# A change to a kernel

A Trainium2 kernel in raw Bass. Each change is traced through the code before it is run; then its result is given, and at the end why.

## The inputs

From the reference program:

~~~python
D_MODEL = 1024
BATCH = 1
SEQ = 256
DEPTH = 1
HEAD_DIM = 64
N_HEADS_NA = 8
N_HEADS_DIL = 8
D_NA = N_HEADS_NA * HEAD_DIM
D_DIL = N_HEADS_DIL * HEAD_DIM
D_MIX = D_NA + D_DIL
GRID_W = 64
NA_ROWS_MAX = 8
NA_COLS = 16
DIL_CONFIGS = ((128, 1), (512, 4), (2048, 16))
Q_BLOCK = 128
PEER_HEADS = 8
PEER_NKEYS = 128
PEER_N = PEER_NKEYS * PEER_NKEYS
PEER_DKEY = 256
PEER_TOPK = 16
PEER_TOKEN_BLOCK = 128
EPS = 1e-6
DEPTH_2 = 2
D_MIX_2 = D_MODEL
GLA_HEADS = 4
GLA_DK = 64
GLA_DV = 128
GLA_WIDTH = GLA_HEADS * GLA_DV
GLA_KEY_WIDTH = GLA_HEADS * GLA_DK
GLA_GATE_RANK = 16
GLA_GATE_TEMP = 16.0
GLA_CHUNK = 64
MLA_HEADS = 4
MLA_NOPE = 128
MLA_ROPE = 64
MLA_QK = MLA_NOPE + MLA_ROPE
MLA_DV = 128
MLA_WIDTH = MLA_HEADS * MLA_DV
MLA_Q_RANK = 256
MLA_KV_RANK = 128
ROPE_THETA = 10000.0
IN_SPLITS = (GLA_KEY_WIDTH, GLA_KEY_WIDTH, GLA_WIDTH, GLA_GATE_RANK, GLA_WIDTH,
             MLA_Q_RANK, MLA_KV_RANK, MLA_ROPE, MLA_WIDTH)
D_IN = sum(IN_SPLITS)
def setup_inputs(seed=0):
    out = dict(first_inputs(seed))
    for name, value in second_inputs(seed + 1).items():
        if name != "x":
            out[name + "_2"] = value
    return out
def setup_inputs(seed=0):
    import zlib
    import numpy as np
    out = dict(_drawn_inputs(seed))
    spreads = {}
    factors = {'norm1_g': 2.939,
     'out_norm_na_g': 3.858,
     'out_norm_dil_g': 3.702,
     'b_gla_gate_2': 8.0,
     'gla_norm_g_2': 4.926,
     'mla_q_norm_g_2': 8.0,
     'mla_kv_norm_g_2': 8.0,
     'q_head_g_2': 8.0,
     'k_head_g_2': 8.0}
    for name, (base, spread) in spreads.items():
        noise = np.random.default_rng([zlib.crc32(name.encode()), seed]).standard_normal(out[name].shape)
        drawn = base * np.exp(spread * noise) if base else spread * noise
        out[name] = __import__('jax').numpy.asarray(drawn.astype(out[name].dtype))
    for name, factor in factors.items():
        out[name] = (out[name] * factor).astype(out[name].dtype)
    return out
~~~

## The kernel

This version passes the check below. Parts that the changes do not touch are left out, as marked.

~~~python
from contextlib import ExitStack
import numpy as np
import concourse.bass as bass
from concourse import mybir
ALU = mybir.AluOpType
ACT = mybir.ActivationFunctionType
F32 = mybir.dt.float32
BF16 = mybir.dt.bfloat16
U32 = mybir.dt.uint32
I32 = mybir.dt.int32
AX = mybir.AxisListType
P = 128
S = 256
NT = S // P
# ... lines 15 to 25 left out
TOPK = 16
SLOTS = PH * TOPK
GROUP = 8
NG = NT * SLOTS // GROUP
DEEP = 8
PIECES = NT * PH // 2
GPP = NG // PIECES
# ... lines 33 to 94 left out
def front_schedule():
# ... lines 96 to 100 left out
    for h in range(NH + 2):
# ... lines 102 to 123 left out
        if h >= NH:
            out.append(("half", 0, h - NH, 0))
    return out + [("half", 1, t, 0) for t in range(NT)]
def y_schedule():
    out = [("ada", 10), ("oT", 1)]
    for t in range(NT):
        out += [("half", ch, t, 1) for ch in range(2)]
# ... lines 131 to 133 left out
def router_schedule():
    return [("q0", 0, 0), ("q0", 0, 1), ("s0", 0), ("q0", 1, 0), ("q0", 1, 1), ("hT", 1), ("s0", 1), ("first", 1), ("pq", 1, 0), ("pq", 1, 1), ("sc", 0, 1), ("pq", 2, 0)]
# ... lines 136 to 138 left out
def mla_schedule():
    return [("ms", 0), ("ms", 1), ("cT2", 0), ("mPT", 0), ("ms", 2), ("ms", 3), ("first half", 0, 0), ("mPT", 1), ("mPV", 0),
            ("first half", 1, 0), ("mPT", 2), ("mPV", 1), ("mPT", 3), ("mPV", 2), ("mPV", 3)]
def plan_banks():
# ... lines 143 to 149 left out
    for job in front_schedule():
# ... lines 151 to 166 left out
        elif kind == "half":
# ... lines 168 to 197 left out
    for t in range(NT):
        for half in range(2):
            b.plan(("h", t, half), (4 if t == 0 else 0) + half)
            b.plan(("peer", t, half), (6 if t == 0 else 2) + half)
# ... lines 202 to 234 left out
    for kind, *rest in mla_schedule():
# ... lines 236 to 242 left out
        elif kind == "first half":
# ... lines 244 to 253 left out
class Chain:
# ... lines 255 to 259 left out
    def wait(self):
        self.eng.wait_ge(self.sem, self.n if self.turn is None else self.turn * self.per + self.n)
    def link(self, ins):
        self.step(ins)
        self.wait()
# ... lines 265 to 269 left out
def program(nc, x, c, ada_w, ada_b, norm1_g, w_in, na_rpb, out_norm_na_g, out_norm_dil_g, w_out, norm2_g,
# ... lines 271 to 274 left out
    with ctx:
# ... lines 276 to 301 left out
        gates = sb("gates", [P, NT * SLOTS])
# ... lines 303 to 354 left out
        def rows_landed(eng, sems, n, b, s, pair=None):
            if pair is None:
                pair = n // 2
            if second(n, b):
                eng.wait_ge(sems[GROUP + s], pair * 16 - 16 * (DEEP // 2 - 1))
            elif isinstance(n, int) and n < DEEP:
                eng.wait_ge(sems[s], 16 * (n + 1))
            else:
                eng.wait_ge(sems[s], pair * 16 + 16 * (DEEP // 2 + 1))
        diag = [modb[:, 4, :].rearrange("p (s m) -> p s m", m=P), region(15200, GROUP, P)]
# ... lines 365 to 440 left out
        act_step, dve_step, pool_step = sem("act_step"), sem("dve_step"), sem("pool_step")
# ... lines 442 to 459 left out
        u_landed = [sem(f"u_landed{i}") for i in range(2 * GROUP)]
        v_landed = [sem(f"v_landed{i}") for i in range(2 * GROUP)]
        u_free = sem("u_free")
        gelu_ready = sem("gelu_ready")
        weights_ready = sem("weights_ready")
        diag_ready = sem("diag_ready")
        v_free = sem("v_free")
# ... lines 467 to 480 left out
        def full(ins, job):
            ins.then_inc(bank_full[banks.jobs[job][0]], 1)
        def await_full(eng, job, l=None):
            b, n = banks.before(job, l)
            eng.wait_ge(bank_full[b], n + 1)
            return bank[b]
        def free(ins, job):
            ins.then_inc(bank_free[banks.jobs[job][0]], 1)
        def drained(eng, job, l=None):
            b, n = banks.before(job, l)
            eng.wait_ge(bank_free[b], n + 1)
# ... lines 492 to 498 left out
        for place, job in ([(i, ("ada", i)) for i in range(4)]
                           + [(0, ("qk", 0, 1)), (1, ("qk", 1, 1)), (2, ("ada", 4)), (3, ("v", 2, 1)), (0, ("qk", 3, 1)),
                              (1, ("ada", 5)), (2, ("ada", 6)), (3, ("qk", 4, 1)), (0, ("ada", 7)), (1, ("v", 5, 1)),
                              (2, ("ada", 8)), (3, ("ada", 9)), (0, ("y", 0, 1)), (1, ("y", 1, 1)), (2, ("ada", 10)),
                              (3, ("ada", 11)), (2, ("first", 1)), (3, ("pq", 1, 1))]):
            w = {"ada": ada_w, "qk": w_in, "v": w_in, "y": w_out, "first": peer_wq, "pq": peer_wq}[job[0]]
            chunk = {"ada": lambda: ADA[job[1]], "first": lambda: 0}.get(job[0], lambda: job[1])()
            W1.append((w, 512 * chunk, job, place))
        W1_PLACE = {job: place for _, _, job, place in W1}
        W1_TURN = {job: sum(e[3] == place for e in W1[:n]) + 1 for n, (_, _, job, place) in enumerate(W1)}
        W1_USES = [sum(e[3] == place for e in W1) for place in range(4)]
        CPL = 8
        def slot512(n):
            return wring[:, n, :].rearrange("p (k m) -> p k m", k=KD)
        def weights1(pe, job):
            pe.wait_ge(w_landed[W1_PLACE[job]], 16 * W1_TURN[job])
            return slot512(W1_PLACE[job])
        DMAS2 = [1, 2, 1, 2, 1, 1, 1, 1]
        def landed2(eng, n, l):
            s = n % 4
            per = 16 * (DMAS2[s] + DMAS2[s + 4])
            here = 16 * sum(DMAS2[j] for j in range(s, n + 1, 4))
            eng.wait_ge(w_landed[s], l * per + 16 * W1_USES[s] + here)
            return wring[:, s, :]
        LAST2 = [("gqk", 1), ("c", 1), ("gv", 1), ("ukv", 1, 1), ("gg", 1), ("mg", 1), ("y2", 0, 1), ("y2", 1, 1)]
        block = ctx.enter_context(nc.Block())
        @block.sync
        def _(sp):
            occupant = {}
            for n, (w, a, job, place) in enumerate(W1):
                if place in occupant:
                    before = occupant[place]
                    if before[0] == "ada":
                        sp.wait_ge(ada_summed, before[1] + 1)
                    else:
                        await_full(sp, before)
                occupant[place] = job
                src, k = chunk_dram(w, 0, a, a + 512), 0
                if n < 4:
                    k = KD // 2
                    sp.dma_start(slot512(place)[:, 0:k, :], src[:, 0:k, :]).then_inc(first_half_landed[n], 16)
                sp.dma_start(slot512(place)[:, k:, :], src[:, k:, :]).then_inc(w_landed[place], 16)
                if job == ("first", 1):
                    for qt in range(NT):
                        await_full(sp, ("O", 1, qt))
                    sp.dma_start(third_queries, chunk_dram(peer_wq, 0, 1024, 1536)).then_inc(queries_landed[2], 16)
            await_full(sp, ("ada", 11))
            sp.wait_ge(rows_ready, 4 * NT)
            sp.dma_start(fourth_queries, chunk_dram(peer_wq, 0, 1536, 2048)).then_inc(queries_landed[3], 16)
            def layer_chunk(n, l):
                dst, s = wring[:, n % 4, :], w_landed[n % 4]
                if n == 3:
                    sp.dma_start(dst[:, 0:1536].rearrange("p (k m) -> p k m", k=2),
                                 w_uq_2[l].rearrange("(k p) n -> p k n", p=P)).then_inc(s, 16)
                    sp.dma_start(dst[:, 1536:2560], w_ukv_2[l]).then_inc(s, 16)
                elif n == 1:
                    d = dst.rearrange("p (k m) -> p k m", k=KD)
                    sp.dma_start(d[:, :, 0:LR], chunk_dram(w_in_2, l, O_LR, O_LR + LR)).then_inc(s, 16)
                    sp.dma_start(d[:, :, LR:LR + CW], chunk_dram(w_in_2, l, O_C, O_C + CW)).then_inc(s, 16)
                else:
                    w, a = {0: (w_in_2, 0), 2: (w_in_2, O_V), 4: (w_in_2, O_GG), 5: (w_in_2, O_MG),
                            6: (w_out_2, 0), 7: (w_out_2, 512)}[n]
                    sp.dma_start(dst.rearrange("p (k m) -> p k m", k=KD), chunk_dram(w, l, a, a + 512)).then_inc(s, 16)
            sp.wait_ge(u_free, NG * GROUP)
# ... lines 563 to 569 stand in the diff
                    await_full(sp, LAST2[n - 4], l)
                    layer_chunk(n, l)
                for n in range(4):
                    await_full(sp, LAST2[n + 4], l)
                    layer_chunk(n, l + 1)
            for n in range(4, CPL):
                await_full(sp, LAST2[n - 4], LAYERS - 1)
                layer_chunk(n, LAYERS - 1)
            sp.wait_ge(x_ready, NT * (3 + LAYERS) - 1)
            sp.dma_start(out[0, 0:P, :], xrow[:, 0, :]).then_inc(out_done, 16)
            sp.wait_ge(last_half_left, 1)
            sp.dma_start(out[0, P:S, 0:512], xrow[:, 1, 0:512]).then_inc(out_done, 16)
            sp.wait_ge(x_ready, NT * (3 + LAYERS))
            sp.dma_start(out[0, P:S, 512:1024], xrow[:, 1, 512:1024]).then_inc(out_done, 16)
            sp.wait_ge(out_done, 48)
        @block.gpsimd
        def _(pool):
            chain = Chain(pool, pool_step)
            chain.step(pool.memset(minus_half, -0.5))
            chain.link(pool.memset(modb[:, 2:6, :].rearrange("p a b -> p (a b)"), 0.0))
            pool.dma_start(modb[0:1, 2:6, :].rearrange("p a b -> p (a b)"), ada_b[:, 2 * D:6 * D]).then_inc(adab_landed, 16)
            pool.wait_ge(ang_ready, 1)
            pool.wait_ge(rstd_ready, 1)
            for t in range(NT):
                for g in range(2):
                    drained(pool, ("xT", t, g))
            for r in range(ROWS):
                pb, qt = 64 * (1 - r % 2), r // 2
                for kr in range(ROWS):
                    src = bass.AP(na_rpb.tensor, (kr - r + 7) * RPB_C - 48, [[1, 64], [RPB_R * RPB_C, 8], [1, 64]])
                    pool.dma_start(na_raw[qt][pb:pb + 64, :, kr * GRID_W:(kr + 1) * GRID_W], src).then_inc(rpb_landed, 16)
            await_full(pool, ("v", 2, 0))
            pool.dma_start(bias[:, 8:16, :, :].rearrange("p h t s -> p (h t s)"), dil_bias_const).then_inc(dil_landed, 16)
            await_full(pool, ("PT", 0))
            pool.dma_start(gains[:, 0, :], final_g.partition_broadcast(P)).then_inc(fing_landed, 16)
            pool.dma_start(gains[:, 2, 0:512], out_norm_na_g[0].partition_broadcast(P)).then_inc(gains_landed, 16)
            pool.dma_start(gains[:, 2, 512:1024], out_norm_dil_g[0].partition_broadcast(P)).then_inc(gains_landed, 16)
            pool.dma_start(gains[:, 1, :], norm2_g[0].partition_broadcast(P)).then_inc(gains_landed, 16)
            pool.dma_start(skrow[:, :, :], peer_subkeys[0].rearrange("s n d -> n s d")).then_inc(sk_landed, 16)
            def load_gains(l):
                at = 0
                for g, n in ((norm_g_2, 1024), (gla_norm_g_2, 128), (mla_q_norm_g_2, 256), (mla_kv_norm_g_2, 128),
                             (q_head_g_2, QK), (k_head_g_2, QK)):
                    pool.dma_start(gains2[:, at:at + n], g[l].partition_broadcast(P)).then_inc(gains2_landed, 16)
                    at += n
                pool.dma_start(bgate, b_gla_gate_2[l].rearrange("(a p) -> p a", p=P), allow_slow_non_contiguous=True).then_inc(gains2_landed, 16)
                pool.dma_start(up[0:LR, :, :], w_gla_gate_up_2[l].rearrange("k (a m) -> k a m", a=2)).then_inc(gains2_landed, 16)
            def gather(dst, table, index, landed):
                wait_alone(pool)
                pool.indirect_dma_start(dst, None, table, bass.IndirectOffsetOnAxis(index, 0)).then_inc(landed, 16)
            def u_rows(n, s, first=False):
                if n == DEEP:
                    if s == 0:
                        await_full(pool, ("sc", 1, 3))
                elif not first:
                    pool.wait_ge(u_free, (n - (1 if n < DEEP else 2)) * GROUP + s + 1)
                i = n * GROUP + s
                gather(u_place(n, n, s), peer_u[0], ids[:, i:i + 1], u_landed[s + GROUP * second(n, n)])
            def v_rows(n, s):
                if 0 < n < DEEP or n > DEEP:
                    pool.wait_ge(v_free, (n - (1 if n < DEEP else 2)) * GROUP + s + 1)
                elif n == 0 and s % (GROUP // 2) == 0:
                    await_full(pool, ("first", 1) if s == 0 else ("pq", 1, 1))
                i = n * GROUP + s
                gather(v_place(n, n, s), peer_v[0], ids[:, i:i + 1], v_landed[s + GROUP * second(n, n)])
            def piece(k):
                for n in range(k * GPP, (k + 1) * GPP):
# ... lines 637 to 641 left out
                    if ahead < NG and ahead % GPP == 0:
                        pool.wait_ge(ids_ready, ahead // GPP + 1)
                    for s in range(GROUP):
                        if ahead < NG:
                            u_rows(ahead, s)
                        v_rows(n, s)
            def inverse_rms(n, *norms):
# ... lines 649 to 652 left out
                chain.wait()
# ... lines 654 to 656 left out
                chain.wait()
# ... lines 658 to 665 left out
            for s in range(GROUP):
                if s % (GROUP // 2) == 0:
                    await_full(pool, ("y", s // (GROUP // 2), 1))
                u_rows(0, s, first=True)
# ... lines 670 to 684 left out
        def _(act):
# ... lines 686 to 782 left out
            def rows_to_psum(t):
                act.wait_ge(rows_ready, 3 * NT + t + 1)
                for half in range(2):
                    pb = claim(act, ("h", t, half))
                    full(act.activation(pb[:, :], hrow[:, t, half * 512:(half + 1) * 512], ACT.Copy), ("h", t, half))
# ... lines 788 to 797 left out
            def gelu(n, b):
                act.wait_ge(u_free, (n + 1) * GROUP)
                act.activation(g8[:, b, :], a8[:, b, :], ACT.Gelu).then_inc(gelu_ready, 1)
            def diagonals(n, b, first=False):
                act.wait_ge(weights_ready, n + 1)
                for s in range(GROUP):
                    if not first:
                        act.wait_ge(v_free, (n - 2) * GROUP + s + 1)
# ... lines 806 to 810 left out
            def evac_queries(job):
                pb = await_full(act, job)
                if job[0] == "first":
# ... lines 814 to 823 left out
            for job in router_schedule():
# ... lines 825 to 832 left out
                elif job[0] == "s0":
                    h = job[1]
                    pb = await_full(act, ("s0", h))
                    free(act.activation(scores[:, 0, 2 * h:2 * h + 2, :].rearrange("p a b -> p (a b)"), pb[:, 0:2 * P], ACT.Copy),
                         ("s0", h))
                elif job == ("pq", 2, 0):
                    gelu(0, 0)
                    diagonals(0, 0, first=True)
# ... lines 841 to 843 left out
                if job == ("s0", 1):
# ... lines 845 to 847 left out
            def piece(k, first=False, last=False, finish=False, early=None):
                for b in range(GPP):
                    if not (first and b == 0):
                        gelu(k * GPP + b, b % 2)
                        diagonals(k * GPP + b, b % 2, first and b < 2)
# ... lines 853 to 860 left out
                    if b == (1 if first else 0) and not last:
# ... lines 862 to 870 left out
            piece(0, first=True, early=0)
# ... lines 872 to 881 left out
            def layer(l, last=False):
# ... lines 883 to 897 left out
                chain.wait()
# ... lines 899 to 912 left out
                chain.wait()
# ... lines 914 to 925 left out
                for t in range(NT):
# ... lines 927 to 945 left out
                    for h in range(MH):
                        i = 8 + 4 * t + h
                        if h == 0:
                            chain.wait()
                        chain.step(act.activation(ssh[:, i:i + 1], ssh[:, i:i + 1], ACT.Identity, bias=ssh[:, 16 + t:17 + t]))
                chain.wait()
# ... lines 952 to 965 left out
                chain.wait()
# ... lines 967 to 997 left out
        def _(pe):
            def transpose_tile(kind, t, rows_before, l=None):
                pe.wait_ge(rows_ready, rows_before + t + 1)
                for g in range(2):
# ... lines 1002 to 1005 left out
                    full(last, (kind, t, g))
            def tile_products(kind, jobs, w, t, l=None, first=0):
                for g in range(2):
                    drained(pe, (kind, t, g), l)
                for j, job in enumerate(jobs, first):
# ... lines 1011 to 1016 left out
                    if t == NT - 1:
                        full(last, job)
            def rows_product(job, w, n, t, l=None, k0=0, wcol=0):
# ... lines 1020 to 1022 left out
                full(last, job)
            def columns_block(job, w, j, i, modulated=False):
# ... lines 1025 to 1030 left out
                if i == 1:
                    full(last, job)
# ... lines 1033 to 1035 left out
            def ada(i):
                pe.wait_ge(ada_summed, i + 1)
                pb = claim(pe, ("ada", i))
                full(pe.matmul(pb[:, :], ones, ada_sum[i % 3], start=True, stop=True), ("ada", i))
# ... lines 1040 to 1042 left out
            full(pe.transpose(pb[:, 0:24], vec_rows[:, :], ident[0:24, 0:24]), ("cols",))
            def first_columns(i):
                pe.wait_ge(ada_summed, i + 1)
                pb = claim(pe, ("adac", i // 2)) if i % 2 == 0 else bank[banks.jobs[("adac", i // 2)][0]]
                for j in range(4):
                    a = 4 * (i % 2) + j
                    for part in range(2):
                        last = pe.matmul(pb[:, a:a + 1], first_sums[:, i, part, j * P:(j + 1) * P], ones[:, 0:1],
                                         start=part == 0, stop=part == 1)
                if i % 2 == 1:
                    full(last, ("adac", i // 2))
# ... lines 1054 to 1059 left out
            def output_half(ch, t, half):
                if ch == 0:
                    drained(pe, ("oT", t, half))
                y = ("y", ch, t)
                w = weights1(pe, ("y", ch, 1))
                pb = claim(pe, y) if half == 0 else bank[banks.jobs[y][0]]
                for k in range(4 * half, 4 * half + 4):
                    last = pe.matmul(pb[:, :], hT[:, k, t * P:(t + 1) * P], w[:, k, :], start=k == 0, stop=k == KD - 1)
                if half == 1:
                    full(last, y)
            def scores_of_pair(h):
# ... lines 1071 to 1076 left out
                for qt in range(NT):
                    for odd in range(2):
# ... lines 1079 to 1081 left out
                        if qt == NT - 1:
                            full(last, ("S", h + odd))
            def transpose_probs(h):
# ... lines 1085 to 1090 left out
                full(last, ("PT", h))
            def times_v(h):
# ... lines 1093 to 1097 left out
                for qt in range(NT):
# ... lines 1099 to 1103 left out
                    if i == 7:
                        full(last, ("O", g, qt))
                if i < 7:
                    last.then_inc(pv_done, 1)
            def transpose_heads(g):
                for t in range(NT):
# ... lines 1110 to 1114 left out
                    full(last, ("oT", t, g))
            for job in front_schedule():
# ... lines 1117 to 1141 left out
                elif kind == "half":
                    output_half(i, job[2], 0)
            def transpose_subkeys():
# ... lines 1145 to 1148 left out
                full(last, ("skT",))
# ... lines 1150 to 1158 left out
            def head_queries(h, i):
                w = weights1(pe, ("first", 1))
                if h == 0 and i == 0:
                    for g in range(2):
                        drained(pe, ("hT", 0, g))
                pb = claim(pe, ("q0", h)) if i == 0 else bank[banks.jobs[("q0", h)][0]]
                a = (2 * h + i) * P
                for k in range(KD):
                    last = pe.matmul(pb[:, i * P:(i + 1) * P], w[:, k, a:a + P], hT[:, k, 0:P], start=k == 0, stop=k == KD - 1)
                if i == 1:
                    full(last, ("q0", h))
            def head_scores(h):
                drained(pe, ("skT",))
                drained(pe, ("q0", h))
                pb = claim(pe, ("s0", h))
                for i in range(2):
                    last = pe.matmul(pb[:, i * P:(i + 1) * P], pqT[:, 2 * h + i, 0:P], skT[:, i, :], start=True, stop=True)
                full(last, ("s0", h))
            def first_queries(t):
                w = weights1(pe, ("first", 1))
                for g in range(2):
                    drained(pe, ("hT", t, g))
                pb = claim(pe, ("first", t))
                for i in range(4):
                    for k in range(KD):
                        last = pe.matmul(pb[:, i * P:(i + 1) * P], w[:, k, i * P:(i + 1) * P], hT[:, k, t * P:(t + 1) * P],
                                         start=k == 0, stop=k == KD - 1)
                full(last, ("first", t))
            def queries(job):
                _, ch, j = job
                if ch == 1:
                    w = weights1(pe, ("pq", 1, 1))
                else:
                    pe.wait_ge(queries_landed[ch], 16)
                    w = third_queries if ch == 2 else fourth_queries
                columns_product(job, w, j)
            def score_keys(job):
                _, t, g = job
                drained(pe, ("skT",))
                if g == 0:
                    drained(pe, ("first", t))
                else:
                    drained(pe, ("pq", g, 0))
                    drained(pe, ("pq", g, 1))
                pb = claim(pe, job)
                for j in range(4):
                    i = 4 * g + j
                    last = pe.matmul(pb[:, j * P:(j + 1) * P], pqT[:, i, t * P:(t + 1) * P], skT[:, i % 2, :],
                                     start=True, stop=True)
                full(last, job)
            def router_step(job):
                if job[0] == "sc":
                    score_keys(job)
                else:
                    queries(job)
            transpose_tile("hT", 0, 3 * NT)
            for job in router_schedule():
                if job[0] == "q0":
                    head_queries(job[1], job[2])
                elif job[0] == "s0":
                    head_scores(job[1])
                elif job[0] == "first":
                    first_queries(job[1])
                elif job[0] == "hT":
# ... lines 1223 to 1237 stand in the diff
                    pe.wait_ge(zeros_set, 1)
                for half in range(2):
                    pb = claim(pe, ("peer", t, half))
                    pe.matmul(pb[:, :], zeros, hrow[:, t, half * 512:(half + 1) * 512], start=True, stop=False,
                              skip_group_check=True)
                if t == 0:
                    for n, jobs in enumerate(late_router()):
                        peer_group(n, n % 2, t)
                        for job in jobs:
                            router_step(job)
                    for n in range(len(late_router()), DEEP):
                        peer_group(n, n % 2, t)
                with pe.Fori(max(t * NG // 4, DEEP // 2), (t + 1) * NG // 4 - t) as m:
                    for b in range(2):
                        peer_group(m * 2 + b, b, t, m)
# ... lines 1253 to 1260 stand in the diff
            def layer(l, final):
                def w512(n):
                    return landed2(pe, n, l).rearrange("p (k m) -> p k m", k=KD)
                def rows_part(job, w, n, t, k0, k1, wcol=0):
                    pb = claim(pe, job, l) if k0 == 0 else bank[banks.jobs[job][0]]
                    for k in range(k0, k1):
                        last = pe.matmul(pb[:, 0:n], hT[:, k, t * P:(t + 1) * P], w[:, k, wcol:wcol + n],
                                         start=k == 0, stop=k == KD - 1)
                    if k1 == KD:
                        full(last, job)
                gqk = [("gqk", j) for j in range(2)]
                tile_products("zT", gqk, w512(0), 0, l)
                w = w512(1)
                rows_part(("c", 0), w, LR + CW, 0, 0, 4)
                transpose_tile("zT", 1, l * (2 * NT) + 4 * NT, l)
                rows_part(("c", 0), w, LR + CW, 0, 4, KD)
                tile_products("zT", gqk, w512(0), 1, l)
                rows_part(("c", 1), w, LR + CW, 1, 0, KD)
                w_v = w512(2)
                rows_part(("gv", 0), w_v, 512, 0, 0, 6)
                for t in range(NT):
                    pe.wait_ge(dve_to_pe, l * 8 + 1 + t)
                    pb = claim(pe, ("cT", t), l)
                    for j in range(3):
                        pe.transpose(pb[:, j * P:(j + 1) * P], crow[:, t, j * P:(j + 1) * P], ident)
                    full(pe.transpose(pb[0:LR, 384:512], lr_row[:, t, :], ident), ("cT", t))
                rows_part(("gv", 0), w_v, 512, 0, 6, KD)
                for t in range(NT):
                    drained(pe, ("cT", t), l)
                pe.wait_ge(gains2_landed, l * 128 + 128)
                pb = claim(pe, ("gl",), l)
                for a in range(2):
                    last = pe.matmul(pb[:, a * S:(a + 1) * S], up[0:LR, a, :], lrT[0:LR, :], start=True, stop=True)
                full(last, ("gl",))
                w = landed2(pe, 3, l)
                wq_, wkv = w[:, 0:1536].rearrange("p (k m) -> p k m", k=2), w[:, 1536:2560]
                for t in range(NT):
                    for hp in range(2):
                        pb = claim(pe, ("uq", t, hp), l)
                        for k in range(2):
                            last = pe.matmul(pb[:, 0:2 * QK], cqT[:, k, t * P:(t + 1) * P], wq_[:, k, hp * 2 * QK:(hp + 1) * 2 * QK],
                                             start=k == 0, stop=k == 1)
                        full(last, ("uq", t, hp))
                        pb = claim(pe, ("ukv", t, hp), l)
                        full(pe.matmul(pb[:, :], cqT[:, 2, t * P:(t + 1) * P], wkv[:, hp * 512:(hp + 1) * 512],
                                       start=True, stop=True), ("ukv", t, hp))
                rows_part(("gv", 1), w_v, 512, 1, 0, KD)
                pe.wait_ge(dve_to_pe, l * 8 + 3)
                pb = claim(pe, ("keT",), l)
                for t in range(NT):
                    for a in range(2):
                        i = 2 * t + a
                        last = pe.transpose(pb[:, i * P:(i + 1) * P], ke[:, a, t * P:(t + 1) * P], ident)
                full(last, ("keT",))
                pbs = [claim(pe, ("A", odd), l) for odd in range(2)]
                for t in range(NT):
                    for a in range(2):
                        i = 2 * t + a
                        for odd in range(2):
                            rows = slice(GDK * odd, GDK * odd + GDK)
                            last = pe.matmul(pbs[odd][:, i * P:(i + 1) * P], ki[rows, a, t * P:(t + 1) * P],
                                             gqT[rows, a, t * P:(t + 1) * P], start=True, stop=True)
                            if i == 2 * NT - 1:
                                full(last, ("A", odd))
# ... lines 1325 to 1329 left out
                for chunks in ((0, 1), (2,)):
                    pbs = {i: claim(pe, ("U", i), l) for i in chunks}
                    for h in range(GH):
                        p0, a = GDK * (h % 2), h // 2
                        for i in chunks:
# ... lines 1335 to 1337 left out
                            if h == GH - 1:
                                full(last, ("U", i))
# ... lines 1340 to 1344 left out
                for t in range(NT):
                    for a in range(2):
                        i = 2 * t + a
                        for odd in range(2):
                            h = 2 * a + odd
                            pe.matmul(pbs[odd][:, i * GDV:(i + 1) * GDV], aT[:, t, h, :], gv[:, t, h * GDV:(h + 1) * GDV],
                                      start=True, stop=False, skip_group_check=True)
                        for cc in range(2):
                            c_ = 2 * t + cc
                            for odd in range(2 if c_ > 0 else 0):
                                rows = slice(GDK * odd, GDK * odd + GDK)
                                last = pe.matmul(pbs[odd][cc * GCH:(cc + 1) * GCH, i * GDV:(i + 1) * GDV],
                                                 gqT[rows, a, c_ * GCH:(c_ + 1) * GCH], state[rows, c_ - 1, a, :],
                                                 start=False, stop=True, skip_group_check=True)
                                if i == 2 * NT - 1 and cc == 1:
                                    full(last, ("go", odd))
                for t in range(NT):
                    pe.wait_ge(dve_to_pe, l * 8 + 4 + t)
                    for kind, src in (("qnT", qrow), ("knT", kvrow)):
# ... lines 1364 to 1366 left out
                        full(last, (kind, t))
                for kind, src in (("qrT", qrr), ("krT", krr)):
# ... lines 1369 to 1373 left out
                    full(last, (kind,))
                rows_part(("mg", 1), w_mg, 512, 1, 0, KD)
                def transpose_context(t, g):
# ... lines 1377 to 1380 left out
                    full(last, ("cT2", t, g))
                def output_part(ch, t, half):
                    if ch == 0:
                        drained(pe, ("cT2", t, half), l)
                    rows_part(("y2", ch, t), w512(6 + ch), 512, t, 4 * half, 4 * half + 4)
                for kind, *rest in mla_schedule():
# ... lines 1387 to 1391 left out
                    elif kind == "first half":
                        output_part(rest[0], rest[1], 0)
                    elif kind == "ms":
# ... lines 1395 to 1400 left out
                        if i % 2 == 0:
                            a = i // 2
                            pbs = [claim(pe, ("ms", i + odd), l) for odd in range(2)]
                            for qt in range(NT):
# ... lines 1405 to 1408 left out
                                for odd in range(2):
# ... lines 1410 to 1412 left out
                                    if qt == NT - 1:
                                        full(last, ("ms", i + odd))
                    elif kind == "mPT":
# ... lines 1416 to 1419 left out
                        full(last, ("mPT", i))
                    else:
                        drained(pe, ("mPT", i), l)
                        for qt in range(NT):
# ... lines 1424 to 1428 left out
                            if i == MH - 1:
                                full(last, ("mo", qt))
# ... lines 1431 to 1446 left out
        def _(dve):
# ... lines 1448 to 1451 left out
            chain.wait()
            chain.link(dve.memset(ones, 1.0))
            dve.sem_inc(consts_set, 1)
            def sum_ada(i, steps=range(KD)):
# ... lines 1456 to 1458 left out
                for k in steps:
# ... lines 1460 to 1463 left out
                    chain.wait()
                    before = modb[:, n // 2, (n % 2) * 512:(n % 2 + 1) * 512] if k == 0 else acc
                    ins = dve.scalar_tensor_tensor(acc, w[:, k, :], csil[:, k:k + 1], before, ALU.mult, ALU.add)
# ... lines 1467 to 1479 left out
            for i in range(4):
# ... lines 1481 to 1493 left out
                chain.wait()
# ... lines 1495 to 1520 left out
            chain.wait()
            for s in range(2):
                chain.step(dve.tensor_scalar(turns[:, :, s, :], ang, 1 / (2 * np.pi), 0.25 * (1 - s), ALU.mult, ALU.add))
            chain.wait()
# ... lines 1525 to 1530 left out
            chain.wait()
# ... lines 1532 to 1536 left out
            def neighbourhood_bias(i):
                qt, part = i // 4, i % 4
                dve.wait_ge(rpb_landed, 16 * ROWS * ROWS)
                chain.step(dve.tensor_tensor(bias[:, 2 * part:2 * part + 2, qt, :], bc(na_window[:, qt, :].unsqueeze(1), 2, S),
                                             na_raw[qt][:, 2 * part:2 * part + 2, :], ALU.subtract))
# ... lines 1542 to 1560 left out
            for job in front_schedule():
# ... lines 1562 to 1564 left out
                elif kind == "S":
                    if h == 0:
                        chain.wait()
# ... lines 1568 to 1581 left out
                    chain.wait()
# ... lines 1583 to 1599 left out
            def add_gated(job, gate, ch, t, ready=None):
# ... lines 1601 to 1604 left out
                ins = dve.tensor_tensor(xrow[:, t, a], xrow[:, t, a], ytmp, ALU.add)
# ... lines 1606 to 1625 left out
            def steps_done():
                chain.wait()
# ... lines 1628 to 1631 left out
            def choose(k, part, h0=0, h1=2, j0=0, j1=TOPK):
                steps_done()
                nh, nj = h1 - h0, j1 - j0
                units = halves[2 * h0:2 * h1] if part < 6 else pairs[h0:h1]
                here = bass.ds(k * 2 * TOPK + h0 * TOPK + j0, nh * TOPK if nh > 1 else nj)
                ab, hits = best_ab[:, h0:h1, :, j0:j1], hit[:, 2 * h0:2 * h1, j0:j1, :]
                hit_rows = [P, 2 * nh, nj, TOPK]
                if part == 0:
                    chain.step(dve.tensor_copy(one_piece[:, 2 * h0:2 * h1, :].rearrange("p a b -> p (a b)"),
                                               scores[:, bass.ds(k, 1), 2 * h0:2 * h1, :].rearrange("p o a b -> p (o a b)")))
                elif part == 6:
                    chain.step(dve.tensor_tensor(cand[:, h0:h1, :].rearrange("p h (a b) -> p h a b", a=TOPK),
                                                 bc(top_v[:, h0:h1, 0, :].unsqueeze(3), nh, TOPK, TOPK),
                                                 bc(top_v[:, h0:h1, 1, :].unsqueeze(2), nh, TOPK, TOPK), ALU.add))
                elif part in (1, 7):
                    for src, v, i in units:
                        chain.step(dve.max(v[:, 0:8], src))
                elif part in (2, 8):
                    for src, v, i in units:
                        chain.step(dve.max_index(i[:, 0:8], v[:, 0:8], src))
                elif part in (3, 9):
                    for src, v, i in units:
                        chain.step(dve.match_replace(src, v[:, 0:8], src, -3.0e38))
                elif part in (4, 10):
                    for src, v, i in units:
                        chain.step(dve.max(v[:, 8:16], src))
                elif part in (5, 11):
                    for src, v, i in units:
                        chain.step(dve.max_index(i[:, 8:16], v[:, 8:16], src))
                elif part == 12:
                    chain.step(dve.tensor_scalar(ab[:, :, 0, :], best_j[:, h0:h1, j0:j1], 4, None, ALU.logical_shift_right))
                    chain.step(dve.tensor_scalar(ab[:, :, 1, :], best_j[:, h0:h1, j0:j1], 15, None, ALU.bitwise_and))
                    chain.step(dve.tensor_tensor(shifted[:, h0:h1, j0:j1], best_v[:, h0:h1, j0:j1],
                                                 bc(best_v[:, h0:h1, 0:1], nh, nj), ALU.subtract))
                    steps_done()
                    if h1 == 2:
                        dve.sem_inc(softmax_shift, 1)
                elif part == 13:
                    chain.step(dve.tensor_tensor(hits, bc(ab.rearrange("p h s k -> p (h s) k").unsqueeze(3), 2 * nh, nj, TOPK),
                                                 iota.unsqueeze(1).unsqueeze(1).to_broadcast(hit_rows), ALU.is_equal))
                elif part == 14:
                    chain.step(dve.tensor_tensor(hits, hits, bc(top_i[:, h0:h1, :, :].rearrange("p h s k -> p (h s) k").unsqueeze(2),
                                                                2 * nh, nj, TOPK), ALU.mult))
                elif part == 15:
                    if nj == TOPK:
                        chain.step(dve.tensor_reduce(picked[:, h0:h1, :, :].rearrange("p h s k -> p (h s k)"),
                                                     hits.rearrange("p h k a -> p (h k) a"), AX.X, ALU.add))
                    else:
                        chain.step(dve.tensor_reduce(picked[:, h0, :, j0:j1], hits, AX.X, ALU.add))
                elif part == 16:
                    chain.step(dve.scalar_tensor_tensor(ids[:, here].rearrange("p (h k) -> p h k", h=nh), picked[:, h0:h1, 0, j0:j1],
                                                        float(NKEY), picked[:, h0:h1, 1, j0:j1], ALU.mult, ALU.add))
                    steps_done()
                    dve.sem_inc(ids_ready if h1 == 2 else first_head_ready, 1)
                else:
                    dve.wait_ge(gate_exp, k + 1)
                    wait_alone(dve)
                    chain.link(dve.tensor_reduce(gsum[:, 0:2], shifted, AX.X, ALU.add))
                    chain.link(dve.reciprocal(gsum[:, 8:10], gsum[:, 0:2]))
                    chain.step(dve.tensor_tensor(gates[:, here].rearrange("p (h k) -> p h k", h=2), shifted,
                                                 bc(gsum[:, 8:10].unsqueeze(2), 2, TOPK), ALU.mult))
            drained(dve, ("s0", 0))
            for part in range(9):
                choose(0, part, 0, 1)
            for part in range(12, 17):
                choose(0, part, 0, 1, 0, GROUP)
            for part in range(9, 12):
# ... lines 1699 to 1710 stand in the diff
                return psum[:, b0:b0 + 2, :].rearrange("p a b -> p (a b)")
            def await_rows(t):
                for part in range(2):
                    await_full(dve, ("h", t, part))
            def release_rows(t):
                for part in range(2):
                    dve.sem_inc(bank_free[banks.jobs[("h", t, part)][0]], 1)
            def product(n, b, s, t, pair):
                rows_landed(dve, u_landed, n, b, s, pair)
                row = u_place(n, b, s)
                dve.tensor_tensor_reduce(row, row, h_psum(t), 1.0, 0.0, ALU.mult, ALU.add,
                                         a8[:, b, s:s + 1]).then_inc(u_free, 1)
            def weights(n, b):
# ... lines 1724 to 1734 stand in the diff
                            i = b * GROUP + s - (GROUP if first else 0)
                            if first and i == 0:
                                drained(dve, ("sc", 0, 1))
                            if 0 <= i < 16:
                                choose(k + 1, i)
                            if i == (15 if first else 16):
                                choose(k + 1, 16)
                            elif i == 20:
                                choose(k + 1, 17)
                        if finish is not None and s in (5, 7):
                            finish(b, s)
                for job in awaited:
                    drained(dve, job)
                if next_piece:
                    chain.wait()
                else:
                    weights(n, b % 2)
            def add_experts(t, part):
                add_gated(("peer", t, part), 5, part, t, x_ready if part == 1 else None)
            def final_norm(t):
                dve.wait_ge(fing_landed, 16)
                dve.wait_ge(x_ready, NT + 2 * t + 1)
                if t == 0:
                    dve.wait_ge(rstd_ready, 2)
                else:
                    dve.wait_ge(inv_rms_ready, 5)
                dve.scalar_tensor_tensor(xrow[:, t, :], xrow[:, t, :], rstd[:, t:t + 1], gains[:, 0, :],
                                         ALU.mult, ALU.mult).then_inc(x_ready, 1)
            def layer_norm(l, t, rms_count, x_count):
                dve.wait_ge(gains2_landed, l * 128 + 128)
                if rms_count is None:
                    dve.wait_ge(rstd_ready, 3)
                else:
                    dve.wait_ge(inv_rms_ready, rms_count)
                dve.wait_ge(x_ready, x_count)
                dve.scalar_tensor_tensor(hrow[:, t, :], xrow[:, t, :], rstd[:, 4 + t:5 + t], g_in, ALU.mult, ALU.mult)\
                    .then_inc(rows_ready, 1)
            half = PIECES // NT
            await_rows(0)
            piece(0, 0, True, first=True, awaited=[("sc", 0, 2)])
            piece(1, 0, True, awaited=[("sc", 0, 3)] + [("sc", 1, g) for g in range(4)])
            with dve.Fori(2, half) as k:
                chain.loop(k - 2, 42)
                piece(k, 0, True)
                chain.end_loop(half - 2)
            release_rows(0)
            await_rows(1)
            def finish_tile_0(b, s):
                if b == 1:
                    add_experts(0, 0 if s == 5 else 1)
                elif b == 2 and s == 7:
                    final_norm(0)
                elif b == 3 and s == 7:
                    layer_norm(0, 0, None, NT + 2)
            piece(half, 1, True, finish=finish_tile_0)
            with dve.Fori(half + 1, PIECES - 1) as k:
                chain.loop(k - (half + 1), 42)
                piece(k, 1, True)
                chain.end_loop(half - 2)
            piece(PIECES - 1, NT - 1, False)
            release_rows(1)
            for part in range(2):
                add_experts(1, part)
            final_norm(1)
            chain.link(dve.memset(aT.rearrange("p a b c -> p (a b c)"), 0.0))
            def layer(l, last=False):
# ... lines 1801 to 1804 left out
                for t in range(NT):
                    chain.step(dve.scalar_tensor_tensor(crow[:, t, QR:QR + KVR], crow[:, t, QR:QR + KVR], rstd[:, 8 + t:9 + t], g_kv,
                                                        ALU.mult, ALU.mult))
                    chain.wait()
# ... lines 1809 to 1814 left out
                chain.wait()
# ... lines 1816 to 1820 left out
                chain.wait()
                dve.sem_inc(dve_to_act, 1)
                b4 = bcum.rearrange("p a (c i) -> p a c i", i=GCH)
                for a in range(2):
                    ins = dve.tensor_tensor(ke[:, a, :].rearrange("p (c i) -> p c i", i=GCH),
                                            bc(b4[:, a, :, GCH - 1:GCH], S // GCH, GCH), b4[:, a, :, :], ALU.subtract)
                    chain.step(ins)
                chain.wait()
# ... lines 1829 to 1836 left out
                chain.wait()
# ... lines 1838 to 1844 left out
                for t in range(NT):
# ... lines 1846 to 1853 left out
                    chain.wait()
# ... lines 1855 to 1862 left out
                    chain.wait()
# ... lines 1864 to 1872 left out
                    chain.wait()
# ... lines 1874 to 1876 left out
                    chain.wait()
# ... lines 1878 to 1890 left out
                for i in (1, 2):
                    pb = await_full(dve, ("U", i), l)
                    for a in range(2):
                        ins = dve.scalar_tensor_tensor(state[:, i, a, :], state[:, i - 1, a, :], e4[:, a, i, GCH - 1:GCH],
# ... lines 1895 to 1900 left out
                    chain.wait()
# ... lines 1902 to 1915 left out
                chain.wait()
                dve.sem_inc(gains2_used, 1)
                dve.sem_inc(linear_out_ready, 1)
                for kind, h, *_ in mla_schedule():
                    if kind == "ms":
# ... lines 1921 to 1934 left out
                        chain.wait()
# ... lines 1936 to 1987 left out
~~~

## The check

Each version is built for the chip and then run in the instruction-level simulator with its race detector on. The run must end, and the outputs must be finite and agree with the reference within bounds. A version can fail by a data race, a semaphore race, a deadlock, NaN or inf, wrong values, a read of memory that it has not written, or a refusal by the build. The simulator fills memory that was never written with NaN and refuses most reads of bytes that still belong to an earlier tile.

## Change 1, to the kernel above

~~~diff
--- before.py
+++ after.py
@@ -563,7 +563,7 @@
             sp.wait_ge(v_free, NG * GROUP - 6)
             for n in range(4):
                 if n == 2:
-                    sp.wait_ge(v_free, NG * GROUP)
+                    await_full(sp, ("peer", NT - 1, 1))
                 layer_chunk(n, 0)
             with sp.Fori(0, LAYERS - 1) as l:
                 for n in range(4, CPL):
@@ -1223,15 +1223,18 @@
                     transpose_tile("hT", 1, 3 * NT)
                 else:
                     router_step(job)
-            def peer_group(n, b, t, pair=None):
+            def peer_group(n, b, t, pair=None, closing=False):
                 pb = [bank[banks.jobs[("peer", t, half)][0]] for half in range(2)]
                 for s in range(GROUP):
                     rows_landed(pe, v_landed, n, b, s, pair)
                     pe.wait_ge(diag_ready, n * GROUP + s + 1)
                     for half in range(2):
                         last = pe.matmul(pb[half][:, :], diag[b][:, s, :], v_place(n, b, s)[:, half * 512:(half + 1) * 512],
-                                         start=False, stop=False, skip_group_check=True)
-                    last.then_inc(v_free, 1)
+                                         start=False, stop=closing and s == GROUP - 1, skip_group_check=True)
+                        if closing and s == GROUP - 1:
+                            full(last, ("peer", t, half))
+                    if not (closing and s == GROUP - 1):
+                        last.then_inc(v_free, 1)
             pe.wait_ge(ids_ready, 1)
             for t in range(NT):
                 if t == 0:
@@ -1253,8 +1256,8 @@
                 if t == 1:
                     peer_group(NG - 2, 0, t)
                     transpose_tile("zT", 0, 4 * NT, 0)
-                    peer_group(NG - 1, 1, t)
-                for half in range(2):
+                    peer_group(NG - 1, 1, t, closing=True)
+                for half in range(2 if t == 0 else 0):
                     pb = bank[banks.jobs[("peer", t, half)][0]]
                     full(pe.matmul(pb[:, :], zeros, hrow[:, t, half * 512:(half + 1) * 512], start=False, stop=True,
                                    skip_group_check=True), ("peer", t, half))
@@ -1699,12 +1702,8 @@
                 choose(0, part, 0, 1)
             for part in range(12, 17):
                 choose(0, part, 0, 1, GROUP, TOPK)
-            drained(dve, ("s0", 1))
-            for part in range(17):
-                choose(0, part, 1, 2)
             dve.memset(zeros, 0.0).then_inc(zeros_set, 1)
             await_full(dve, ("ada", 11))
-            choose(0, 17)
             chain.wait()
             def h_psum(t):
                 b0 = banks.jobs[("h", t, 0)][0]
@@ -1724,11 +1723,22 @@
                 dve.wait_ge(gelu_ready, n + 1)
                 dve.tensor_tensor(w8[:, b, :], g8[:, b, :], gates[:, bass.ds(n * GROUP, GROUP)], ALU.mult).then_inc(weights_ready, 1)
             dve.wait_ge(rows_ready, 4 * NT)
+            def second_head(s):
+                if s == 0:
+                    drained(dve, ("s0", 1))
+                for part in (2 * s, 2 * s + 1):
+                    choose(0, part, 1, 2)
+                if s == GROUP - 1:
+                    choose(0, 16, 1, 2)
+                    choose(0, 17)
+                    chain.wait()
             def piece(k, t, next_piece, first=False, finish=None, awaited=()):
                 for b in range(GPP):
                     n = k * GPP + b
                     for s in range(GROUP):
                         product(n, b % 2, s, t, k * (GPP // 2) + b // 2)
+                        if first and b == 0:
+                            second_head(s)
                         if s == (0 if first and b == 1 else 1) and not (first and b == 0):
                             weights(n - 1, (b + 1) % 2)
                         if next_piece:
~~~

### Trace

1. The hunks in order.
 - SP: before `layer_chunk(2, 0)`, the wait `v_free >= NG * GROUP` becomes `await_full(sp, ("peer", NT - 1, 1))`. This touches wring slots 2 and 3.
 - PE `peer_group`: with `closing`, the s=7 matmuls carry `stop=True` and increment `bank_full`, and the last `v_free` increment is dropped.
 - PE tail: `closing=True` on group NG-1; the zero-matmul closing runs for t=0 only.
 - DVE: head 1's `choose` parts 0-16 and `choose(0, 17)` leave the straight line.
 - DVE: `second_head(s)` is defined, and is called after each product of group 0 in `piece(0, ..., first=True)`.

2. Constants. Eight heads times 16 gives SLOTS=128, so NG = 2*128/8 = 32, PIECES = 8 and GPP = 4. NG*GROUP = 256. Piece 0 covers groups 0-3: groups 0 and 1 are head 0's slots, groups 2 and 3 are head 1's.

3. v_free total. Each row does one `last.then_inc(v_free, 1)` except s=7 of group 31, so the final value is 255. Does a printed waiter ask for more?
 - SP asks 256-6 = 250, which is met.
 - `v_rows(31, 7)` asks (31-2)*8+8 = 240.
 - `diagonals(31)` asks (31-2)*8+8 = 240.
 - The old SP wait for 256 is the one replaced.
 No printed waiter needs 256. ACT and DVE lines after the pieces are partly left out; no printed line there reads v_free.

4. SP order for slots 2 and 3. `("peer", 1, 1)` sits in bank 2+1 = 3. Its full increment hangs on the half=1, s=7 matmul of group 31, the last matmul of the accumulation. The Trainium skill's TensorE page states that matmuls start and complete in program order, so every earlier read of V rows and diagonals is finished when it fires. The half=0 matmul is earlier too. The new wait is as strong as 256 was. Could another increment of bank 3's semaphore meet it? The next job in the bank needs the bank freed, and `add_experts(1, 1)` comes after this same full. The order holds.

5. Accumulation of t=1. `pe.matmul(pb[:, :], zeros, hrow..., start=True, stop=False)` still opens both banks. Groups 16-31 add with `start=False`. The old last matmul added a product with zeros, so removing it changes no sum. The PSUM page says the stop flag has no observable effect on the chip; here it sits on a write of all 512 columns. `transpose_tile("zT", 0, ...)` between groups 30 and 31 claims planned banks of its own and stood there before. Each closing matmul gets exactly one increment: `full` for its half, with v_free excluded by the `if not`. `full` is counted once per half for each t. For t=0 `range(2 if t == 0 else 0)` keeps the former closing, and `peer_group` there has closing=False.

6. Which DVE parts run where? s=0 gives parts 0,1; s=1 gives 2,3; s=3 gives 6,7; s=6 gives 12,13; s=7 gives 14,15, then 16 and 17, then `chain.wait()`. All 17 parts of head 1 run once and in order. `choose(1, i)` starts at b=1, since i = b*8+s-8 is negative throughout b=0. Thus head 0's and head 1's scratch is not overwritten by piece 1 before `choose(0, 17)` has read `shifted`. The number of chain steps before `chain.loop(k - 2, 42)` is unchanged, only their place.

7. Gates. `weights(0, 0)` first runs at b=1, s=0, after product(1,0). It reads `gates[:, 0:8]`, which `choose(0, 17)` writes; the `chain.wait()` ending `second_head(7)` orders the write first. It also waits gelu_ready >= 1. Gates for groups 1-3 are in the same 32 columns.

8. Does the new order form a cycle through the pool? product(0,s) waits u_landed[s] >= 16. That gather is `u_rows(0, s, first=True)`, which waits for ("y", 0 or 1, 1), finished by PE in the front. Its indices are head 0's slots 0-7, announced by `first_head_ready` in `choose(0, 16, 0, 1, 0, GROUP)`, issued before the move. The pool's wait line is left out, but a separate semaphore for the first head exists, and printed `ids_ready` waits in `piece` come only for `ahead % GPP == 0`. Group 1 is head 0 as well, and `u_rows(1, s)` needs product(0,s). Groups 2 and 3 need ids_ready=1, which now arrives after product(0,7) and before product(1,0). Nothing in group 0 needs them.

9. Does PE close a cycle? `pe.wait_ge(ids_ready, 1)` follows the whole router schedule, so scores ("s0", 1) are already issued. DVE then needs ("s0", 1) drained by ACT and the h rows of tile 0 in banks 4 and 5. Peer work and late router jobs come after this wait. In the former order they already depended on product(0) through weights and diagonals for group 0, so the claim of h(0) cannot depend on them.

10. Does ACT close a cycle? DVE now needs `rows_to_psum(0)` before softmax_shift is raised at s=6 (part 12), whereas it formerly raised softmax_shift before awaiting the rows. If ACT waited for softmax_shift before copying the rows, the two would hang. The call sites lie in left-out lines (825-832, 841-847). What is printed: `gelu(0, 0)` at ("pq", 2, 0) waits u_free >= 8, met by product(0,7), which precedes the wait for gate_exp on DVE; `diagonals(0)` waits weights_ready=1, so the exp must stand before that job. No printed line puts the exp before the rows; this remains the open risk.

11. Other moved waits. `await_full(dve, ("ada", 11))` and `rows_ready >= 4 * NT` now precede head 1. SP loads ada chunk 11 before ("first", 1), whose weights the router begins with, so neither depends on head 1. `zeros` is now set earlier; PE reads it for t=1 after many later `choose` calls, so it cannot share bytes with their scratch.

12. Same-engine neighbours. product writes its U row and a8; `choose` touches scores, best and hit scratch. These already alternated in later pieces, and each `choose` opens with `steps_done()`. The operands are the same as before, so legality is unaltered.

13. Weighing. The count, bank, gate and index orders all close. The riskiest new access is weights(0) reading gates produced inside the loop, closed by `chain.wait()` in `second_head`. The remaining doubt is the unprinted place of ACT's row copy relative to its exp, which would be a hang. The forecast is a pass.

Verdict before the run: it passes the check (chance of passing: 77 in 100).

### Result

The version passed the check. It also gave the right result on a Trainium2 chip.

## Why change 1 passed

A near version failed with a data race:

~~~text
RaceCondition: Single-core race (core 0)
READ(gates) without proper synchronization with prior op WRITE(gates) which is DVE instruction #312, but this READ is only synchronized with DVE instructions through #311.
Prior Instruction I-7072 : DVE TensorTensor wait:S[dve_step]>=191 out=[dt.float32@gates_set:[[256, 128], [1, 32]]] in=[dt.float32@R_set+10560:[[16384, 128], [1, 32]], dt.float32@small_set+216:[[256, 128], [1, 2], [0, 16]]] op=AluOpType.mult  update:S[dve_step]++1
[cut]
~~~

From that version to this one:

~~~diff
--- before.py
+++ after.py
@@ -1732,4 +1732,5 @@
                     choose(0, 16, 1, 2)
                     choose(0, 17)
+                    chain.wait()
             def piece(k, t, next_piece, first=False, finish=None, awaited=()):
                 for b in range(GPP):
~~~

The most breakable place is the hand-over of `gates` inside DVE. The change moves `choose(0, 17)` away from the `chain.wait()` that followed it and into `second_head`, called in group 0 at s=7. That call's last step writes `gates[:, here]`, 32 columns for piece 0.

At group 1, s=0, `weights(0, 0)` reads `gates[:, bass.ds(n * GROUP, GROUP)]`, the first 8 of them. It waits only on `gelu_ready`, and the next `choose(1, 0)`, with its `steps_done()`, is issued after it. The `chain.wait()` that ends `second_head` is therefore what makes the write complete first.

The near version lacked only that line. Its message names the TensorTensor I-7072, DVE instruction #312, which writes 32 columns of `gates`, and a READ synchronized only through #311. The message does not print the reader; by the code it is likely the `tensor_tensor` in `weights(0, 0)`.

The rule comes from the message and from the Trainium skill's VectorE page: issue order on one engine does not make a read after a write safe; a semaphore wait does.

In the kernel before the change the `chain.wait()` after `choose(0, 17)` protected this pair. In later pieces the `chain.wait()` under `if next_piece:` does so.

The trace in hindsight. The forecast was right. Step 7 decided it: the `chain.wait()` ending `second_head(7)` stands between the write of `gates` and `weights(0, 0)`, and step 13 names that pair as the riskiest access. The near version's run confirms it.

Recounted: 32 groups, 255 increments of `v_free`, bank 3 for `("peer", 1, 1)`, and 240 for `v_rows(31, 7)` and `diagonals(31)` all agree with the code. 

Steps 8 and 10 rested on left-out lines: the pool's wait for the first head, and ACT's order of row copy and exp. Step 9 argued the absence of a cycle indirectly. The result settles these doubts for this version: no hang was met, in the simulator or in the stated chip run.

To carry over. When a producer on VectorE is moved away from the wait that followed it, find its first reader on the same engine in the new order and check that a semaphore wait covering the producer's last step stands between them.
